# A change to a kernel

A Trainium2 kernel in Tile. Each change is traced through the code before it is run; then its result is given, and at the end why.

## The inputs

From the reference program:

~~~python
D_MODEL = 1024
BATCH = 1
SEQ = 2048
DEPTH = 1
GRID_W = 64
CTX_LEN = 256
SSD_HEAD_DIM = 64
D_SSD = D_MODEL
SSD_HEADS = D_SSD // SSD_HEAD_DIM
D_STATE = 128
D_CONV = 5
CHUNK = 128
D_POOL = D_MODEL
POOL_WINDOWS = (2, 4, 8, 16)
N_POOL_GROUPS = len(POOL_WINDOWS)
POOL_GROUP_DIM = D_POOL // N_POOL_GROUPS
D_MIX = D_SSD + D_POOL
D_XBC = D_SSD + 2 * D_STATE
D_IN_PROJ = D_SSD + D_XBC + 2 * SSD_HEADS + D_POOL
D_FF = ((8 * D_MODEL // 3 + 255) // 256) * 256
DEEPNORM_ALPHA = (2 * DEPTH) ** 0.25
DEEPNORM_BETA = (8 * DEPTH) ** -0.25
LN_EPS = 1e-5
kernel_name = 'hybrid_ssd_pool_deepnorm_dit_block'
_first_inputs = setup_inputs
_narrow_inputs = setup_inputs
~~~

The reference program's inputs, by name, type and shape:

~~~text
x: float32 [1, 2048, 1024]
c: float32 [1, 1024]
ctx: float32 [1, 256, 1024]
c_ctx: float32 [1024]
emb_ln_g: float32 [1024]
emb_ln_b: float32 [1024]
w_ada: float32 [1, 1024, 6144]
b_ada: float32 [1, 6144]
in_proj: float32 [1, 1024, 3360]
conv_w: float32 [1, 5, 1280]
conv_b: float32 [1, 1280]
dt_bias: float32 [1, 2, 16]
a_log: float32 [1, 2, 16]
d_skip: float32 [1, 16]
ssd_norm_g: float32 [1, 1024]
pool_w: float32 [1, 4, 256, 256]
pool_scale: float32 [1, 1024]
w_out: float32 [1, 2048, 1024]
ln1_g: float32 [1, 1024]
ln1_b: float32 [1, 1024]
w_gate: float32 [1, 1024, 2816]
w_up: float32 [1, 1024, 2816]
w_down: float32 [1, 2816, 1024]
ln2_g: float32 [1, 1024]
ln2_b: float32 [1, 1024]
~~~

## The kernel

This version passes the check below. Parts that the changes do not touch are left out, as marked.

~~~python
import math
from contextlib import ExitStack
import concourse.bass as bass
import concourse.tile as tile
from concourse import mybir
from concourse._compat import with_exitstack
F32 = mybir.dt.float32
F32R = mybir.dt.float32r
I32 = mybir.dt.int32
AF = mybir.ActivationFunctionType
ALU = mybir.AluOpType
P = 128
D = 1024
KB = D // P
T = 2048
NCH = T // P
TC = 256
NCC = TC // P
H = 16
HD = 64
DFF = 2816
NFF = DFF // P
EPS = 1e-5
ALPHA = 2.0 ** 0.25
O_X, O_B, O_C, O_DT, O_U = 1024, 2048, 2176, 2304, 2336
WINDOWS = (2, 4, 8, 16)
ROWS, COLS = 32, 64
@with_exitstack
def hybrid_block_kernel(ctx: ExitStack, tc: tile.TileContext, a: dict, out: bass.AP, dbg=None):
    nc = tc.nc
    mult, add, sub, amin = ALU.mult, ALU.add, ALU.subtract, ALU.min
# ... lines 32 to 40 stand in the diff
        return pmm.tile([P, 512], F32, tag="mm", name="mm")
    def ps_tr():
        return ptr.tile([P, 512], F32, tag="tr", name="tr")
    def ps_ss():
        return pss.tile([P, 512], F32, tag="ss", name="ss")
    def load(dst, src):
        nc.sync.dma_start(dst, src)
    def store(dst, src):
        nc.sync.dma_start(dst, src)
    def f32(ap):
        return ap.bitcast(F32)
    def mm(ps, lhsT, rhs, start, stop):
        nc.tensor.matmul(ps, lhsT=lhsT, rhs=rhs, start=start, stop=stop)
    def mm3(ps, lh, ll, rh, rl, nk, first=True, last=True):
        for k in range(nk):
            mm(ps, lh(k), rh(k), first and k == 0, False)
            mm(ps, lh(k), rl(k), False, False)
            mm(ps, ll(k), rh(k), False, last and k == nk - 1)
    def rsqrt(v, n, tag, eng=None):
        eng = eng or nc.vector
        i = small.tile([P, n], I32, tag=tag + "i", name=tag + "i")
        r = small.tile([P, n], F32, tag=tag + "r", name=tag + "r")
# ... lines 63 to 69 stand in the diff
            eng.tensor_tensor(out=r, in0=r, in1=t, op=mult)
        return r
    def ln_stats(x, st, mv):
        nc.vector.bn_stats(out=st[:, 0, :], in_=x[:, 0:512])
        nc.vector.bn_stats(out=st[:, 1, :], in_=x[:, 512:1024])
        nc.vector.bn_aggr(out=mv, in_=st)
    con = cst.tile([P, 6 * P], F32, name="con")
    load(con, a["consts"][:, 0:6 * P])
    ident, m_ui, m_li, m_us, m_ls, m_one = (con[:, i * P:(i + 1) * P] for i in range(6))
    vrow = small.tile([P, P], F32, tag="vrow", name="vrow", bufs=1)
    nc.gpsimd.memset(vrow, 0.0)
    r0 = 0
    for name, n in (("emb_ln_g", 8), ("emb_ln_b", 8), ("ln1_g", 8), ("ln1_b", 8), ("pool_scale", 8),
                    ("ssd_norm_g", 8), ("conv_b", 10), ("conv_w", 50)):
        src = a[name]
# ... lines 85 to 94 left out
    load(hv[:, 32:64], a["a_log"].rearrange("o a b -> (o a b)").partition_broadcast(P))
    load(hv[:, 64:80], a["d_skip"].rearrange("o a -> (o a)").partition_broadcast(P))
    dskip = hv[:, 64:80]
    cvec = small.tile([P, 2, 8], F32, tag="cvec", name="cvec", bufs=1)
    load(cvec[:, 0, :], a["c"].rearrange("o (p k) -> p (o k)", p=P))
    load(cvec[:, 1, :], a["c_ctx"].rearrange("(p k) -> p k", p=P))
    sil = cst.tile([P, 8, 32], F32, name="sil")
    nc.gpsimd.memset(sil, 0.0)
    nc.scalar.activation(out=sil[:, :, 0:2], in_=cvec.rearrange("p r k -> p k r"), func=AF.Silu)
    aneg = cst.tile([P, 32], F32, name="aneg")
    nc.scalar.activation(out=aneg, in_=hv[:, 32:64], func=AF.Exp)
    nc.vector.tensor_scalar(out=aneg, in0=aneg, scalar1=-1.0, scalar2=None, op0=mult)
    xbc_d = dram.tile([T, D + P], F32, name="xbc_d")
# ... lines 108 to 119 stand in the diff
    def ada_rows(g, wpool, kq, bufs):
        brow = wpool.tile([P, 512], F32, tag="brow", name="brow", bufs=1)
        nc.gpsimd.memset(brow, 0.0)
        for q in range(4):
            c0 = g * 2048 + q * 512
            load(brow[32 * q:32 * q + 2, :], b_ada[:, c0:c0 + 512].rearrange("o n -> (o n)").partition_broadcast(2))
        ps = ps_mm()
        for kk in range(0, KB, kq):
            ws = []
            for q in range(4):
                c0 = g * 2048 + q * 512
                w = wpool.tile([P, kq, 512], F32, tag="wada", name="wada", bufs=bufs)
                load(w, w_ada[:, kk:kk + kq, c0:c0 + 512])
                ws.append(w)
            for k in range(kq):
                for q in range(4):
                    mm(ps[32 * q:32 * q + 32, :], sil[:, kk + k, :], ws[q][:, k, :],
                       kk + k == 0, kk + k == KB - 1)
        rows = wpool.tile([P, 512], F32, tag="rows", name="rows", bufs=1)
        nc.vector.tensor_tensor(out=rows, in0=ps, in1=brow, op=add)
        return rows
    def ada_cols(rows, q0, nq, dst):
        pt = ps_tr()
        for b in range(4):
            nc.tensor.transpose(pt[:, b * P:(b + 1) * P], rows[:, b * P:(b + 1) * P], ident)
        view = pt.rearrange("p (b q x) -> p b q x", b=4, q=4)
        for r in range(2):
            nc.vector.tensor_copy(dst[:, r].rearrange("p s (q b) -> p b (s q) ", b=4),
                                  view[:, :, q0:q0 + nq, r])
    mod1 = cst.tile([P, 2, 2, 8], F32, name="mod1")
    modA = cst.tile([P, 2, 8], F32, name="modA")
    modB = cst.tile([P, 2, 8], F32, name="modB")
    stat = cst.tile([P, NCH, 2], F32, name="stat")
    coef_d = dram.tile([P, 5, NCH, 32], F32, name="coef_d")
    hf0 = dram.tile([P, D], F32, name="hf0")
    hb0 = dram.tile([P, D], F32, name="hb0")
    def ln_h(src, nt, t0, r, tp, HT, LT, keep):
        st = small.tile([P, 4, 2, 6], F32, tag="st", name="st")
        mv = small.tile([P, 4, 2], F32, tag="mv", name="mv")
        ve = small.tile([P, 4], F32, tag="ve", name="ve")
        xs = []
        for i in range(nt):
            x = tp.tile([P, D], F32, tag="lnx", name="lnx", bufs=4)
            load(x, src[t0 + i * P:t0 + (i + 1) * P, :])
            ln_stats(x, st[:, i], mv[:, i])
            xs.append(x)
        nc.vector.tensor_scalar(out=ve[:, 0:nt], in0=mv[:, 0:nt, 1], scalar1=EPS, scalar2=None, op0=add)
        rs = rsqrt(ve[:, 0:nt], nt, f"rs{nt}")
        if keep:
            c0 = t0 // P
# ... lines 170 to 185 stand in the diff
        raw = wp.tile([P, KB, P], F32, tag="wraw", name="wraw", bufs=2)
        load(raw, in_proj[:, :, c0:c0 + P])
        wh = wp.tile([P, KB, P], F32R, tag="wh", name="wh", bufs=2)
        wl = wp.tile([P, KB, P], F32R, tag="wl", name="wl", bufs=2)
        nc.scalar.copy(wh, raw)
        nc.gpsimd.tensor_tensor(out=wl, in0=raw, in1=f32(wh), op=sub)
        return wh, wl
    def load_wdt(wp):
        raw = wp.tile([P, KB, 32], F32, tag="dtraw", name="dtraw", bufs=1)
        load(raw, in_proj[:, :, O_DT:O_DT + 32])
        wd = wp.tile([P, KB, P], F32R, tag="wdt", name="wdt", bufs=1)
        nc.vector.memset(f32(wd)[:, :, 64:P], 0.0)
        nc.scalar.copy(wd[:, :, 0:32], raw)
        nc.vector.tensor_tensor(out=wd[:, :, 32:64], in0=raw, in1=f32(wd[:, :, 0:32]), op=sub)
        return wd
    def proj(w, HT, LT, n):
        ps = ps_mm()
        wh, wl = w
        mm3(ps[:, 0:n], lambda k: wh[:, k, :], lambda k: wl[:, k, :], lambda k: HT[:, k, :], lambda k: LT[:, k, :], KB)
        return ps
    def proj_dt(wd, HT, LT, nt, tp, dst):
        n = nt * P
        ps = ps_mm()
# ... lines 209 to 213 left out
        pt = ps_tr()
# ... lines 215 to 222 left out
        bias = hv[:, 0:32].unsqueeze(1).broadcast_to([P, n, 32])
# ... lines 224 to 266 left out
    def heads(ap):
        return ap.rearrange("p (h d) -> p h d", d=HD)
    def bch(ap, n=H, m=HD):
        return ap.unsqueeze(2).broadcast_to([P, n, m])
    def add_state(hn, hp, dec, xw, bt):
        if hp is not None:
            nc.vector.tensor_tensor(out=heads(hn), in0=heads(hp), in1=bch(dec), op=mult)
        for g in range(2):
            ps = ps_ss()
            mm(ps, bt, xw[:, g * 512:(g + 1) * 512], True, True)
            s = slice(g * 512, (g + 1) * 512)
            if hp is not None:
                nc.vector.tensor_tensor(out=hn[:, s], in0=hn[:, s], in1=ps, op=add)
            else:
                nc.vector.tensor_copy(hn[:, s], ps)
# ... lines 282 to 285 left out
    HT = [hpa.tile([P, KB, 512], F32R, name=f"HT{i}") for i in range(2)]
    LT = [hpa.tile([P, KB, 512], F32R, name=f"LT{i}") for i in range(2)]
    sw = ExitStack()
    wp = sw.enter_context(pool("wp", "right"))
    sc = ExitStack()
    cvp = sc.enter_context(pool("cvp", "right"))
    dtv = cvp.tile([P, NCH, 32], F32, name="dtv")
# ... lines 293 to 295 left out
        rows = ada_rows(0, adp, 2, 8)
# ... lines 297 to 309 left out
        wd = load_wdt(cx)
# ... lines 311 to 313 left out
        for blk in (8, 0, 1, 2, 3, 4, 5, 6, 7):
# ... lines 315 to 325 left out
        for dr, order, dst in ((0, (0, 1), hf0), (1, (1, 0), hb0)):
# ... lines 327 to 337 left out
    def conv_main(st, s, ps, blk):
        raw = st.pop("raw", None)
        if raw is None:
            raw = cvp.tile([P, 518], F32, tag="raw", name="raw", bufs=4)
# ... lines 342 to 344 left out
            nxt = cvp.tile([P, 518], F32, tag="raw", name="raw", bufs=4)
# ... lines 346 to 352 left out
        t0 = 512 * s - 2
# ... lines 354 to 358 left out
        pt = ps_tr()
# ... lines 360 to 369 left out
        else:
            nc.scalar.copy(tk, pt.rearrange("p (i x) -> p i x", x=P))
            store(xbc_d[t0:t0 + 512, cols].rearrange("(i p) n -> p i n", p=P), tk)
        if s == 3:
            pe = ps_tr()
            nc.tensor.transpose(pe[0:2, 0:P], cv[:, 512:514], ident)
            te = cvp.tile([2, P], F32, tag="te", name="te", bufs=2)
            nc.scalar.copy(te, pe[0:2, 0:P])
            store(xbc_d[T - 2:T, cols], te)
    wdt = load_wdt(cvp)
    w8, w9 = load_w(wp, O_X + 8 * P), load_w(wp, O_X + 9 * P)
    st8, st9 = {}, {}
    for s in range(4):
        ln_h(x_in, 4, s * 512, 0, lnp, HT[s], LT[s], True)
        proj_dt(wdt, HT[s], LT[s], 4, cvp, dtv[:, 4 * s:4 * s + 4, :])
# ... lines 385 to 398 stand in the diff
            for i, t in enumerate((dtv, acum, eac, wend, cdec)):
                store(coef_d[:, i], t)
            for g in range(4):
                pt = ps_tr()
                nc.tensor.transpose(pt[:, 0:P], acum[:, 4 * g:4 * g + 4, :].rearrange("p c h -> p (c h)"), ident)
# ... lines 404 to 410 stand in the diff
    psct = pl.tile([P, 4 * 96], F32, name="psct")
    load(psct, a["consts"][:, 6 * P:])
    psc = psct.rearrange("p (w x) -> p w x", w=4)
    def pool_block(u, w, ci):
        m = w // 2
        rs, cs = psc[:, ci, 0:32], psc[:, ci, 32:96]
        u3 = u.rearrange("p (r c) -> p r c", c=COLS)
        V = nc.vector
        def buf():
            return pl.tile([P, 3072], F32, tag="T", name="T", bufs=2)
# ... lines 421 to 426 left out
        def tt(o, x, y):
# ... lines 428 to 453 left out
        for lo, hi in ((0, m), (33 - m, 32)):
# ... lines 455 to 461 left out
        while k < w:
            b = buf()
            if 2 * k == w:
                nxt = rowv(b)[:, 0:32]
                tt(nxt, cur[:, :, 8 - m:72 - m], cur[:, :, 8 - m + k:72 - m + k])
            else:
                nxt = colv(b)
                n = 64 + 2 * m - 2 * k
                tt(nxt[:, :, 8 - m:8 - m + n], cur[:, :, 8 - m:8 - m + n], cur[:, :, 8 - m + k:8 - m + k + n])
            cur = nxt
            k *= 2
        for lo, hi in ((0, m), (65 - m, 64)):
            if lo < hi:
# ... lines 475 to 481 stand in the diff
            ps = proj(w, HT[s], LT[s], 512)
            nc.scalar.copy(u[:, s * 512:(s + 1) * 512], ps)
# ... lines 484 to 521 stand in the diff
    nc.vector.scalar_tensor_tensor(out=A2, in0=mod2[:, 0, 1], scalar=1.0, in1=v_l1g, op0=add, op1=mult)
    nc.vector.scalar_tensor_tensor(out=B2, in0=mod2[:, 0, 1], scalar=1.0, in1=v_l1b, op0=add, op1=mult)
    nc.vector.tensor_tensor(out=B2, in0=B2, in1=mod2[:, 0, 0], op=add)
# ... lines 525 to 533 stand in the diff
    with pool("w2p") as w2p:
        g1b = w2p.tile([P, D], F32, name="g1b")
        load(g1b, g_d[0, :].partition_broadcast(P))
        W2H = [w2p.tile([P, D], F32R, name=f"W2H{k}") for k in range(KB)]
        W2L = [w2p.tile([P, D], F32R, name=f"W2L{k}") for k in range(KB)]
        with pool("w2s") as w2s:
            pw = w2s.tile([P, 8, 256], F32, name="pw")
            load(pw, a["pool_w"].rearrange("o g (b p) n -> p (o g b) n", p=P))
            for g in range(4):
# ... lines 543 to 554 left out
                for ob in range(2):
                    pt = ps_tr()
# ... lines 557 to 583 left out
        hb = bp.tile([P, D], F32, tag="hb", name="hb", bufs=2)
        load(hb, hb0)
        for c in range(NCH - 1, -1, -1):
            rows_c = slice(c * P, (c + 1) * P)
            store(hb_d[rows_c, :], hb)
            if c > 0:
                xt = bp.tile([P, D + P], F32, tag="xt", name="xt", bufs=2)
                load(xt, xbc_d[rows_c, :])
                nc.gpsimd.tensor_tensor(out=heads(xt[:, 0:D]), in0=heads(xt[:, 0:D]), in1=bch(wend[:, c, H:2 * H]), op=mult)
                hn = bp.tile([P, D], F32, tag="hb", name="hb", bufs=2)
                add_state(hn, hb, cdec[:, c, H:2 * H], xt[:, 0:D], xt[:, D:D + P])
                hb = hn
            dh, dl = [], []
            for q in range(2):
                d = bp.tile([P, 4, P], F32, tag="d", name="d", bufs=3)
                load(d, dp_d[q * 512:(q + 1) * 512, rows_c].rearrange("(k p) t -> p k t", p=P))
                dh.append(bp.tile([P, 4, P], F32R, tag="dh", name="dh", bufs=3))
                dl.append(bp.tile([P, 4, P], F32R, tag="dl", name="dl", bufs=3))
# ... lines 602 to 608 left out
            for nh in range(2):
                n = slice(nh * 512, (nh + 1) * 512)
                ps = ps_mm()
                mm3(ps, lambda k: dh[k // 4][:, k % 4, :], lambda k: dl[k // 4][:, k % 4, :], lambda k: W2H[k][:, n], lambda k: W2L[k][:, n], KB)
                nc.vector.tensor_tensor(out=x[:, n], in0=x[:, n], in1=ps, op=add)
            store(base_d[rows_c, :], x)
            if c >= NCH - KB:
                k = NCH - 1 - c
                raw = bp.tile([P, D], F32, tag="bx", name="wyraw", bufs=2)
                load(raw, w_out[:, k, :])
                nc.vector.scalar_tensor_tensor(out=raw, in0=raw, scalar=v_ng[:, k:k + 1], in1=g1b, op0=mult, op1=mult)
                nc.scalar.copy(WyH[k], raw)
# ... lines 621 to 711 stand in the diff
            ln_stats(bs, st, mv)
# ... lines 713 to 719 stand in the diff
                    nc.tensor.transpose(pt[:, k * P:(k + 1) * P], bs[:, (4 * g + k) * P:(4 * g + k + 1) * P], ident)
# ... lines 721 to 817 stand in the diff
def _consts():
    import numpy as np
    i = np.arange(P)
    k, m = i[:, None], i[None, :]
    mats = [k == m, k <= m, k >= m, k < m, k > m, np.ones((P, P))]
    c = np.zeros((P, 6 * P + 4 * 96), np.float32)
    for n, t in enumerate(mats):
        c[:, n * P:(n + 1) * P] = t
    for n, w in enumerate(WINDOWS):
# ... lines 827 to 831 left out
def kernel(**inputs):
# ... lines 833 to 836 left out
    arrays, args = {}, {}
    for name in _INS:
        v = np.ascontiguousarray(inputs[name])
        arrays[f"in_{name}"] = v
        args[name] = nc.dram_tensor(f"in_{name}", v.shape, mybir.dt.from_np(v.dtype), kind="ExternalInput").ap()
    arrays["in_consts"] = _consts()
    args["consts"] = nc.dram_tensor("in_consts", arrays["in_consts"].shape, F32, kind="ExternalInput").ap()
# ... lines 844 to 848 left out
~~~

## The check

Each version is built for the chip and then run in the instruction-level simulator with its race detector on. The run must end, and the outputs must be finite and agree with the reference within bounds. A version can fail by a data race, a semaphore race, a deadlock, NaN or inf, wrong values, a read of memory that it has not written, or a refusal by the build. The simulator fills memory that was never written with NaN and refuses most reads of bytes that still belong to an earlier tile. Tile gives a tile its slot at its first write; tiles of one tag take their slots in the order in which the code first writes them, while other ready work may be reordered; a deadlock over slots is found when the kernel is built. The race detector takes semaphore waits and drains, with what follows from them, as order. Queue order serves between TensorE's matmuls and transposes, except in the row-tile case below; on another engine it does not order a compute instruction's write after an earlier compute instruction's read, whatever the distance. It also counts as data races, when nothing orders them, two engines on one PSUM bank and 32-partition quadrant, reads included; two matmuls from different row tiles of one tiling mode into one bank and quadrant; and two Pool instructions in which different Q7 cores both read or both write the same 16 partitions, the cores being counted from each operand's start partition. A wait on an engine's compute instruction covers its earlier compute instructions. Most reads of SBUF or PSUM bytes last written under another tensor's name are refused, padding included.

## Change 1, to the kernel above

~~~diff
--- before.py
+++ after.py
@@ -32,9 +32,10 @@
     dram = ctx.enter_context(tc.tile_pool(name="dram", bufs=1, space=bass.MemoryType.DRAM))
     cst = ctx.enter_context(tc.tile_pool(name="cst", bufs=1))
     small = ctx.enter_context(tc.tile_pool(name="small", bufs=2))
-    pmm = ctx.enter_context(tc.tile_pool(name="pmm", bufs=4, space=bass.MemoryType.PSUM))
-    ptr = ctx.enter_context(tc.tile_pool(name="ptr", bufs=2, space=bass.MemoryType.PSUM))
-    pss = ctx.enter_context(tc.tile_pool(name="pss", bufs=2, space=bass.MemoryType.PSUM))
+    psm = ExitStack()
+    pmm = psm.enter_context(tc.tile_pool(name="pmm", bufs=4, space=bass.MemoryType.PSUM, reuse_waits="tile"))
+    ptr = psm.enter_context(tc.tile_pool(name="ptr", bufs=2, space=bass.MemoryType.PSUM, reuse_waits="tile"))
+    pss = psm.enter_context(tc.tile_pool(name="pss", bufs=2, space=bass.MemoryType.PSUM, reuse_waits="tile"))
     def pool(name, side="left"):
         return tc.tile_pool(name=name, bufs=1, side=side, reuse_waits="tile")
     def ps_mm():
@@ -63,7 +64,7 @@
         t = small.tile([P, n], F32, tag=tag + "t", name=tag + "t")
         nc.vector.tensor_scalar(out=i, in0=v.bitcast(I32), scalar1=1, scalar2=None, op0=ALU.logical_shift_right)
         nc.vector.tensor_scalar(out=r.bitcast(I32), in0=i, scalar1=-1.0, scalar2=float(0x5F3759DF), op0=mult, op1=add)
-        for _ in range(4):
+        for _ in range(3):
             eng.tensor_tensor(out=t, in0=r, in1=r, op=mult)
             eng.tensor_tensor(out=t, in0=t, in1=v, op=mult)
             eng.tensor_scalar(out=t, in0=t, scalar1=-0.5, scalar2=1.5, op0=mult, op1=add)
@@ -108,12 +109,14 @@
     bt_d = dram.tile([P, T], F32, name="bt_d")
     ct_d = dram.tile([P, T], F32, name="ct_d")
     dp_d = dram.tile([D, T], F32, name="dp_d")
-    sz_d = dram.tile([T, D], F32, name="sz_d")
+    sz_d = dram.tile([D, T], F32, name="sz_d")
+    w_d = dram.tile([NCH, P, H * P], F32, name="w_d")
     base_d = dram.tile([T, D], F32, name="base_d")
     hb_d = dram.tile([NCH * P, D], F32, name="hb_d")
     ar_d = dram.tile([NCH, 2, H, P], F32, name="ar_d")
-    ax1_d = dram.tile([T, D], F32, name="ax1_d")
-    h2_d = dram.tile([D, T], F32, name="h2_d")
+    x1_d = dram.tile([T, D], F32, name="x1_d")
+    y_d = dram.tile([2, 7, 512, 512], F32, name="y_d")
+    hid_d = dram.tile([DFF, 2, 2, 512], F32, name="hid_d")
     g_d = dram.tile([2, D], F32, name="g_d")
     w_ada = a["w_ada"].rearrange("o (p k) n -> p (o k) n", p=P)
     b_ada = a["b_ada"]
@@ -170,16 +173,16 @@
             nc.gpsimd.tensor_scalar(out=stat[:, c0:c0 + nt, 0], in0=mv[:, 0:nt, 0], scalar1=1.0, scalar2=0.0, op0=mult, op1=add)
             nc.gpsimd.tensor_scalar(out=stat[:, c0:c0 + nt, 1], in0=rs, scalar1=1.0, scalar2=0.0, op0=mult, op1=add)
         for i in range(nt):
-            nc.vector.tensor_scalar(out=xs[i], in0=xs[i], scalar1=mv[:, i, 0:1], scalar2=rs[:, i:i + 1], op0=sub, op1=mult)
+            nc.gpsimd.tensor_scalar(out=xs[i], in0=xs[i], scalar1=mv[:, i, 0:1], scalar2=rs[:, i:i + 1], op0=sub, op1=mult)
         n = nt * P
         for k in range(KB):
             pt = ps_tr()
             for i in range(nt):
                 nc.tensor.transpose(pt[:, i * P:(i + 1) * P], xs[i][:, k * P:(k + 1) * P], ident)
             h = tp.tile([P, 512], F32, tag="h32", name="h32", bufs=2)
-            nc.vector.tensor_scalar(out=h[:, 0:n], in0=pt[:, 0:n], scalar1=modA[:, r, k:k + 1], scalar2=modB[:, r, k:k + 1], op0=mult, op1=add)
+            nc.scalar.activation(out=h[:, 0:n], in_=pt[:, 0:n], func=AF.Identity, scale=modA[:, r, k:k + 1], bias=modB[:, r, k:k + 1])
             nc.scalar.copy(HT[:, k, :], h[:, 0:n])
-            e = nc.gpsimd if k % 2 else nc.vector
+            e = nc.vector if k % 4 == 3 else nc.gpsimd
             e.tensor_tensor(out=LT[:, k, :], in0=h[:, 0:n], in1=f32(HT[:, k, :]), op=sub)
     in_proj = a["in_proj"].rearrange("o (k p) n -> p (o k) n", p=P)
     def load_w(wp, c0):
@@ -385,14 +388,9 @@
         conv_main(st8, s, proj(w8, HT[s], LT[s], 512), 8)
         conv_main(st9, s, proj(w9, HT[s], LT[s], 512), 9)
     sl.close()
-    sd = ExitStack()
-    dtp = sd.enter_context(pool("dtp", "right"))
-    for blk in range(8):
-        w = load_w(wp, O_X + blk * P)
-        st = {}
-        for s in range(4):
-            conv_main(st, s, proj(w, HT[s], LT[s], 512), blk)
-        if blk == 0:
+    mod2 = cst.tile([P, 2, 2, 8], F32, name="mod2")
+    def dt_stage():
+        with pool("dtp", "right") as dtp:
             acum, eac, wend, cdec = (dtp.tile([P, NCH, 32], F32, name=n) for n in ("acum0", "eac0", "wend0", "cdec0"))
             softplus(dtv, NCH, dtp)
             ssd_coef(dtv, NCH, dtp, acum, eac, wend, cdec)
@@ -404,7 +402,29 @@
                 ar = dtp.tile([P, P], F32, tag="ar", name="ar", bufs=1)
                 nc.scalar.copy(ar, pt[:, 0:P])
                 store(ar_d[4 * g:4 * g + 4].rearrange("c d h i -> (c d h) i"), ar)
-    sd.close()
+    def x_block(blk):
+        w = load_w(wp, O_X + blk * P)
+        st = {}
+        for s in range(4):
+            conv_main(st, s, proj(w, HT[s], LT[s], 512), blk)
+    x_block(0)
+    dt_stage()
+    with pool("zp", "right") as zp:
+        x_block(1)
+        x_block(2)
+        rows = ada_rows(1, zp, 1, 6)
+        for q in range(2):
+            store(g_d[0:1, q * 512:(q + 1) * 512], rows[32 * q:32 * q + 1, :])
+        ada_cols(rows, 2, 2, mod2[:, :, 0:1])
+        x_block(3)
+        x_block(4)
+        rows = ada_rows(2, zp, 1, 6)
+        for q in range(2):
+            store(g_d[1:2, q * 512:(q + 1) * 512], rows[32 * (q + 2):32 * (q + 2) + 1, :])
+        ada_cols(rows, 0, 2, mod2[:, :, 1:2])
+        x_block(5)
+        x_block(6)
+        x_block(7)
     sc.close()
     su = ExitStack()
     pl = su.enter_context(pool("pl", "right"))
@@ -475,7 +495,7 @@
                 nc.gpsimd.tensor_tensor(out=cur[:, :, lo:hi], in0=cur[:, :, lo:hi],
                                         in1=cs[:, lo:hi].unsqueeze(1).broadcast_to([P, ROWS, hi - lo]), op=mult)
         V.scalar_tensor_tensor(out=u3, in0=cur, scalar=1.0 / (w * w), in1=u3, op0=mult, op1=sub)
-    for blk in range(8):
+    for blk in range(7, -1, -1):
         w = load_w(wp, O_U + blk * P)
         u = pl.tile([P, T], F32, tag="u", name="u", bufs=2)
         for s in range(4):
@@ -484,38 +504,47 @@
         pool_block(u, WINDOWS[blk // 2], blk // 2)
         store(dp_d[blk * P:(blk + 1) * P, :], u)
     su.close()
+    def scores(c, kp, acum, dtv):
+        rows_c = slice(c * P, (c + 1) * P)
+        bc = kp.tile([P, 2, P], F32, tag="bc", name="bc", bufs=2)
+        load(bc[:, 0, :], bt_d[:, rows_c])
+        load(bc[:, 1, :], ct_d[:, rows_c])
+        ps = ps_ss()
+        mm(ps[:, 0:P], bc[:, 0, :], bc[:, 1, :], True, True)
+        cb = kp.tile([P, 2, P], F32, tag="cb", name="cb", bufs=2)
+        nc.vector.tensor_tensor(out=cb[:, 0, :], in0=ps[:, 0:P], in1=m_ui, op=mult)
+        nc.vector.tensor_tensor(out=cb[:, 1, :], in0=ps[:, 0:P], in1=m_li, op=mult)
+        for g in range(2):
+            rf = kp.tile([P, 8, P], F32, tag="rf", name="rf", bufs=2)
+            rb = kp.tile([P, 8, P], F32, tag="rb", name="rb", bufs=2)
+            m = kp.tile([P, 8, P], F32, tag="m", name="m", bufs=2)
+            for dr, t in ((0, rf), (1, rb)):
+                load(t.rearrange("p h i -> p (h i)"), ar_d[c, dr, 8 * g:8 * g + 8, :].rearrange("h i -> (h i)").partition_broadcast(P))
+            for hh in range(8):
+                h = 8 * g + hh
+                nc.vector.tensor_scalar(out=rf[:, hh], in0=rf[:, hh], scalar1=acum[:, c, h:h + 1], scalar2=0.0, op0=sub, op1=amin)
+                nc.scalar.activation(out=rb[:, hh], in_=rb[:, hh], func=AF.Relu, bias=acum[:, c, H + h:H + h + 1], scale=-1.0)
+                nc.gpsimd.tensor_scalar(out=m[:, hh], in0=cb[:, 1, :], scalar1=dtv[:, c, H + h:H + h + 1], scalar2=0.0, op0=mult, op1=add)
+            (nc.vector if g else nc.gpsimd).tensor_tensor(out=rf, in0=rf, in1=rb, op=sub)
+            nc.scalar.activation(out=rf, in_=rf, func=AF.Exp)
+            for hh in range(8):
+                h = 8 * g + hh
+                nc.vector.scalar_tensor_tensor(out=m[:, hh], in0=cb[:, 0, :], scalar=dtv[:, c, h:h + 1], in1=m[:, hh], op0=mult, op1=add)
+            nc.vector.tensor_tensor(out=rf, in0=rf, in1=m, op=mult)
+            store(w_d[c, :, g * 1024:(g + 1) * 1024], rf.rearrange("p h i -> p (h i)"))
+    with pool("kp", "right") as kp:
+        cz = kp.tile([P, 2, NCH, 32], F32, name="cz")
+        load(cz, coef_d[:, 0:2])
+        for blk in range(8):
+            w = load_w(wp, blk * P)
+            for s in range(4):
+                ps = proj(w, HT[s], LT[s], 512)
+                sz = kp.tile([P, 512], F32, tag="sz", name="sz", bufs=2)
+                nc.scalar.activation(out=sz, in_=ps, func=AF.Silu)
+                store(sz_d[blk * P:(blk + 1) * P, s * 512:(s + 1) * 512], sz)
+            scores(2 * blk, kp, cz[:, 1], cz[:, 0])
+            scores(2 * blk + 1, kp, cz[:, 1], cz[:, 0])
     sw.close()
-    with pool("zp", "right") as zp:
-        mod2 = cst.tile([P, 2, 2, 8], F32, name="mod2")
-        rows = ada_rows(1, zp, 1, 6)
-        for q in range(2):
-            store(g_d[0:1, q * 512:(q + 1) * 512], rows[32 * q:32 * q + 1, :])
-        ada_cols(rows, 2, 2, mod2[:, :, 0:1])
-        rows = ada_rows(2, zp, 1, 6)
-        for q in range(2):
-            store(g_d[1:2, q * 512:(q + 1) * 512], rows[32 * (q + 2):32 * (q + 2) + 1, :])
-        ada_cols(rows, 0, 2, mod2[:, :, 1:2])
-    ph2z = ExitStack()
-    zp = ph2z.enter_context(pool("zw", "right"))
-    for nh in range(2):
-        wz = []
-        for k in range(KB):
-            raw = zp.tile([P, 512], F32, tag="zraw", name="zraw", bufs=2)
-            load(raw, in_proj[:, k, nh * 512:(nh + 1) * 512])
-            wh = zp.tile([P, 512], F32R, tag="zh", name="zh", bufs=9)
-            wl = zp.tile([P, 512], F32R, tag="zl", name="zl", bufs=9)
-            nc.scalar.copy(wh, raw)
-            nc.gpsimd.tensor_tensor(out=wl, in0=raw, in1=f32(wh), op=sub)
-            wz.append((wh, wl))
-        for c in range(NCH):
-            s, o = c // 4, (c % 4) * P
-            ps = ps_mm()
-            mm3(ps, lambda k: HT[s][:, k, o:o + P], lambda k: LT[s][:, k, o:o + P],
-                lambda k: wz[k][0], lambda k: wz[k][1], KB)
-            sz = zp.tile([P, 512], F32, tag="sz", name="sz", bufs=3)
-            nc.scalar.activation(out=sz, in_=ps, func=AF.Silu)
-            store(sz_d[c * P:(c + 1) * P, nh * 512:(nh + 1) * 512], sz)
-    ph2z.close()
     ph2.close()
     A2 = cst.tile([P, 8], F32, name="A2")
     B2 = cst.tile([P, 8], F32, name="B2")
@@ -525,9 +554,9 @@
     w_out = a["w_out"].rearrange("o (k p) n -> p (o k) n", p=P)
     ph3 = ExitStack()
     cfp = ph3.enter_context(pool("cfp"))
-    coef = cfp.tile([P, 5, NCH, 32], F32, name="coef")
-    load(coef, coef_d)
-    dtv, acum, eac, wend, cdec = (coef[:, i] for i in range(5))
+    coef = cfp.tile([P, 3, NCH, 32], F32, name="coef")
+    load(coef, coef_d[:, 2:5])
+    eac, wend, cdec = (coef[:, i] for i in range(3))
     wyp = ph3.enter_context(pool("wyp"))
     WyH = [wyp.tile([P, D], F32R, name=f"WyH{k}") for k in range(KB)]
     WyL = [wyp.tile([P, D], F32R, name=f"WyL{k}") for k in range(KB)]
@@ -621,91 +650,74 @@
                 nc.vector.tensor_tensor(out=WyL[k], in0=raw, in1=f32(WyH[k]), op=sub)
         sb.close()
     with pool("sp") as sp:
-        l1g = sp.tile([P, D], F32, name="l1g")
-        l1b = sp.tile([P, D], F32, name="l1b")
-        load(l1g, a["ln1_g"].rearrange("o n -> (o n)").partition_broadcast(P))
-        load(l1b, a["ln1_b"].rearrange("o n -> (o n)").partition_broadcast(P))
-        nc.gpsimd.tensor_scalar(out=l1g, in0=l1g, scalar1=ALPHA, scalar2=0.0, op0=mult, op1=add)
-        nc.gpsimd.tensor_scalar(out=l1b, in0=l1b, scalar1=ALPHA, scalar2=0.0, op0=mult, op1=add)
         hf = sp.tile([P, D], F32, tag="hf", name="hf", bufs=2)
         load(hf, hf0)
-        for c in range(NCH):
+        h2e = None
+        def scan_in(c, hf):
             rows_c = slice(c * P, (c + 1) * P)
             xt = sp.tile([P, D + P], F32, tag="xt", name="xt", bufs=2)
             load(xt, xbc_d[rows_c, :])
-            bc = sp.tile([P, 2, P], F32, tag="bc", name="bc", bufs=2)
-            load(bc[:, 0, :], bt_d[:, rows_c])
-            load(bc[:, 1, :], ct_d[:, rows_c])
+            ctk = sp.tile([P, P], F32, tag="ctk", name="ctk", bufs=2)
+            load(ctk, ct_d[:, rows_c])
             hb = sp.tile([P, D], F32, tag="hbp", name="hbp", bufs=2)
             load(hb, hb_d[rows_c, :])
-            sz = sp.tile([P, D], F32, tag="sz", name="sz", bufs=2)
-            load(sz, sz_d[rows_c, :])
-            bs = sp.tile([P, D], F32, tag="bs", name="bs", bufs=2)
-            load(bs, base_d[rows_c, :])
-            ps = ps_ss()
-            mm(ps[:, 0:P], bc[:, 0, :], bc[:, 1, :], True, True)
-            cb = sp.tile([P, 2, P], F32, tag="cb", name="cb", bufs=2)
-            nc.vector.tensor_tensor(out=cb[:, 0, :], in0=ps[:, 0:P], in1=m_ui, op=mult)
-            nc.vector.tensor_tensor(out=cb[:, 1, :], in0=ps[:, 0:P], in1=m_li, op=mult)
-            dx = sp.tile([P, D], F32, tag="dx", name="dx", bufs=1)
-            nc.gpsimd.tensor_tensor(out=heads(dx), in0=heads(xt[:, 0:D]), in1=bch(dskip), op=mult)
-            y = sp.tile([P, D], F32, tag="y", name="y", bufs=1)
+            wt = sp.tile([P, H, P], F32, tag="wt", name="wt", bufs=2)
+            load(wt.rearrange("p h i -> p (h i)"), w_d[c])
+            sz = sp.tile([P, KB, P], F32, tag="sz", name="sz", bufs=2)
+            load(sz, sz_d[:, rows_c].rearrange("(k p) t -> p k t", p=P))
+            t = sp.tile([P, D], F32, tag="t", name="t", bufs=2)
+            nc.gpsimd.tensor_tensor(out=heads(t), in0=heads(xt[:, 0:D]), in1=bch(dskip), op=mult)
             for g in range(2):
                 n = slice(g * 512, (g + 1) * 512)
-                rf = sp.tile([P, 8, P], F32, tag="rf", name="rf", bufs=2)
-                rb = sp.tile([P, 8, P], F32, tag="rb", name="rb", bufs=2)
-                m = sp.tile([P, 8, P], F32, tag="m", name="m", bufs=1)
-                load(rf, ar_d[c, 0, 8 * g:8 * g + 8, :].rearrange("h i -> (h i)").partition_broadcast(P).rearrange("p (h i) -> p h i", i=P))
-                load(rb, ar_d[c, 1, 8 * g:8 * g + 8, :].rearrange("h i -> (h i)").partition_broadcast(P).rearrange("p (h i) -> p h i", i=P))
-                for hh in range(8):
-                    h = 8 * g + hh
-                    nc.vector.tensor_scalar(out=rf[:, hh], in0=rf[:, hh], scalar1=acum[:, c, h:h + 1], scalar2=0.0, op0=sub, op1=amin)
-                    nc.scalar.activation(out=rb[:, hh], in_=rb[:, hh], func=AF.Relu, bias=acum[:, c, H + h:H + h + 1], scale=-1.0)
-                    nc.gpsimd.tensor_scalar(out=m[:, hh], in0=cb[:, 1, :], scalar1=dtv[:, c, H + h:H + h + 1], scalar2=0.0, op0=mult, op1=add)
-                nc.vector.tensor_tensor(out=rf, in0=rf, in1=rb, op=sub)
-                nc.scalar.activation(out=rf, in_=rf, func=AF.Exp)
-                for hh in range(8):
-                    h = 8 * g + hh
-                    nc.vector.scalar_tensor_tensor(out=m[:, hh], in0=cb[:, 0, :], scalar=dtv[:, c, h:h + 1], in1=m[:, hh], op0=mult, op1=add)
-                nc.vector.tensor_tensor(out=rf, in0=rf, in1=m, op=mult)
                 pf, pb = ps_ss(), ps_ss()
-                mm(pf, bc[:, 1, :], hf[:, n], True, True)
-                t1 = sp.tile([P, 512], F32, tag="t1", name="t1", bufs=1)
+                mm(pf, ctk, hf[:, n], True, True)
+                mm(pb, ctk, hb[:, n], True, True)
+                t1 = sp.tile([P, 512], F32, tag="t1", name="t1", bufs=2)
                 nc.vector.tensor_tensor(out=heads(t1), in0=heads(pf), in1=bch(eac[:, c, 8 * g:8 * g + 8], 8), op=mult)
-                mm(pb, bc[:, 1, :], hb[:, n], True, True)
                 t2 = sp.tile([P, 512], F32, tag="t2", name="t2", bufs=1)
                 nc.vector.tensor_tensor(out=heads(t2), in0=heads(pb), in1=bch(eac[:, c, H + 8 * g:H + 8 * g + 8], 8), op=mult)
                 nc.gpsimd.tensor_tensor(out=t1, in0=t1, in1=t2, op=add)
-                nc.gpsimd.tensor_tensor(out=t1, in0=t1, in1=dx[:, n], op=add)
-                pd = ps_ss()
-                for hh in range(8):
-                    mm(pd[:, hh * HD:(hh + 1) * HD], rf[:, hh], xt[:, (8 * g + hh) * HD:(8 * g + hh + 1) * HD], True, True)
-                nc.vector.tensor_tensor(out=y[:, n], in0=t1, in1=pd, op=add)
-                nc.vector.tensor_tensor(out=y[:, n], in0=y[:, n], in1=sz[:, n], op=mult)
+                nc.gpsimd.tensor_tensor(out=t[:, n], in0=t[:, n], in1=t1, op=add)
+            hn = None
             if c < NCH - 1:
-                nc.gpsimd.tensor_tensor(out=heads(xt[:, 0:D]), in0=heads(xt[:, 0:D]), in1=bch(wend[:, c, 0:H]), op=mult)
+                xw = sp.tile([P, D], F32, tag="xw", name="xw", bufs=1)
+                nc.gpsimd.tensor_tensor(out=heads(xw), in0=heads(xt[:, 0:D]), in1=bch(wend[:, c, 0:H]), op=mult)
                 hn = sp.tile([P, D], F32, tag="hf", name="hf", bufs=2)
-                add_state(hn, hf, cdec[:, c, 0:H], xt[:, 0:D], xt[:, D:D + P])
-                hf = hn
-            ss = small.tile([P, 2], F32, tag="ssq", name="ssq")
-            nc.scalar.activation(out=dx, in_=y, func=AF.Square, accum_out=ss[:, 0:1])
-            nc.vector.tensor_scalar(out=ss[:, 1:2], in0=ss[:, 0:1], scalar1=1.0 / D, scalar2=EPS, op0=mult, op1=add)
-            r = rsqrt(ss[:, 1:2], 1, "ry")
-            nc.vector.tensor_scalar(out=y, in0=y, scalar1=r, scalar2=None, op0=mult)
+                add_state(hn, hf, cdec[:, c, 0:H], xw, xt[:, D:D + P])
+            return hn, (xt, wt, sz, t)
+        def scan_y(xt, wt, sz, t):
             yh = sp.tile([P, KB, P], F32R, tag="yh", name="yh", bufs=2)
             yl = sp.tile([P, KB, P], F32R, tag="yl", name="yl", bufs=2)
+            y = sp.tile([P, KB, P], F32, tag="y", name="y", bufs=1)
             for g in range(2):
-                pt = ps_tr()
-                for k in range(4):
-                    nc.tensor.transpose(pt[:, k * P:(k + 1) * P], y[:, (4 * g + k) * P:(4 * g + k + 1) * P], ident)
-                o = yh[:, 4 * g:4 * g + 4, :].rearrange("p k t -> p (k t)")
-                nc.scalar.copy(o, pt)
-                nc.vector.tensor_tensor(out=yl[:, 4 * g:4 * g + 4, :].rearrange("p k t -> p (k t)"), in0=pt, in1=f32(o), op=sub)
+                ps = ps_tr()
+                for q in range(4):
+                    pr = 4 * g + q
+                    o = slice(q * P, (q + 1) * P)
+                    mm(ps[:, o], t[:, pr * P:(pr + 1) * P], ident, True, False)
+                    for e in range(2):
+                        mm(ps[64 * e:64 * e + 64, o], xt[:, pr * P + 64 * e:pr * P + 64 * e + 64], wt[:, 2 * pr + e], False, True)
+                k = slice(4 * g, 4 * g + 4)
+                nc.vector.tensor_tensor(out=y[:, k, :], in0=ps.rearrange("p (k t) -> p k t", t=P), in1=sz[:, k, :], op=mult)
+                nc.scalar.copy(yh[:, k, :], y[:, k, :])
+                nc.gpsimd.tensor_tensor(out=yl[:, k, :], in0=y[:, k, :], in1=f32(yh[:, k, :]), op=sub)
+                nc.scalar.activation(out=y[:, k, :], in_=y[:, k, :], func=AF.Square)
+            sq = sp.tile([P, P], F32, tag="sq", name="sq", bufs=1)
+            nc.vector.tensor_reduce(out=sq, in_=y.rearrange("p k t -> p t k"), axis=mybir.AxisListType.X, op=add)
+            ps = ps_ss()
+            mm(ps[:, 0:2], sq, m_one[:, 0:2], True, True)
+            ve = small.tile([P, 1], F32, tag="ssq", name="ssq")
+            nc.vector.tensor_scalar(out=ve, in0=ps[:, 0:1], scalar1=1.0 / D, scalar2=EPS, op0=mult, op1=add)
+            return yh, yl, rsqrt(ve, 1, "ry")
+        def out_proj(c, yh, yl, r):
+            rows_c = slice(c * P, (c + 1) * P)
+            bs = sp.tile([P, D], F32, tag="bs", name="bs", bufs=3)
+            load(bs, base_d[rows_c, :])
             for nh in range(2):
                 n = slice(nh * 512, (nh + 1) * 512)
                 ps = ps_mm()
                 mm3(ps, lambda k: yh[:, k, :], lambda k: yl[:, k, :], lambda k: WyH[k][:, n], lambda k: WyL[k][:, n], KB)
-                nc.vector.tensor_tensor(out=bs[:, n], in0=bs[:, n], in1=ps, op=add)
+                nc.vector.scalar_tensor_tensor(out=bs[:, n], in0=ps, scalar=r, in1=bs[:, n], op0=mult, op1=add)
             st = small.tile([P, 2, 6], F32, tag="st1", name="st1")
             mv = small.tile([P, 2], F32, tag="mv1", name="mv1")
             ve = small.tile([P, 1], F32, tag="ve1", name="ve1")
@@ -713,7 +725,11 @@
             nc.vector.tensor_scalar(out=ve, in0=mv[:, 1:2], scalar1=EPS, scalar2=None, op0=add)
             r = rsqrt(ve, 1, "r1")
             nc.vector.tensor_scalar(out=bs, in0=bs, scalar1=mv[:, 0:1], scalar2=r, op0=sub, op1=mult)
-            h2 = sp.tile([P, KB, P], F32, tag="h2", name="h2", bufs=1)
+            store(x1_d[rows_c, :], bs)
+            return bs
+        def to_ffn(c, bs):
+            nonlocal h2e
+            h2 = sp.tile([P, KB, P], F32, tag="h2", name="h2", bufs=2)
             for g in range(2):
                 pt = ps_tr()
                 for k in range(4):
@@ -721,97 +737,179 @@
                 for k in range(4):
                     kk = 4 * g + k
                     nc.scalar.activation(out=h2[:, kk, :], in_=pt[:, k * P:(k + 1) * P], func=AF.Identity, bias=B2[:, kk:kk + 1], scale=A2[:, kk:kk + 1])
-            store(h2_d[:, rows_c].rearrange("(k p) t -> p k t", p=P), h2)
-            ax = sp.tile([P, D], F32, tag="ax", name="ax", bufs=1)
-            nc.gpsimd.tensor_tensor(out=ax, in0=bs, in1=l1g, op=mult)
-            nc.gpsimd.tensor_tensor(out=ax, in0=ax, in1=l1b, op=add)
-            store(ax1_d[rows_c, :], ax)
+            half, o = c // 8, slice((c % 8) // 2 * P, (c % 8) // 2 * P + P)
+            def put(op, src):
+                store(y_d[half, op, :, o].rearrange("(k p) t -> p k t", p=P), src)
+            if c % 2 == 0:
+                h2e = h2
+                put(0, h2[:, 0:4])
+                put(1, h2[:, 4:8])
+                return
+            y11, y21, y12, y22 = h2e[:, 0:4], h2e[:, 4:8], h2[:, 0:4], h2[:, 4:8]
+            put(2, y22)
+            tt = [sp.tile([P, 4, P], F32, tag=f"T{i}", name=f"T{i}", bufs=1) for i in range(4)]
+            for i, (x, y) in enumerate(((y12, y11), (y22, tt[0]), (y22, y12), (y21, tt[1]))):
+                nc.vector.tensor_tensor(out=tt[i], in0=x, in1=y, op=sub)
+                put(3 + i, tt[i])
+        pend_o = pend_f = None
+        for c in range(NCH):
+            hf, args = scan_in(c, hf)
+            if pend_f:
+                to_ffn(*pend_f)
+            ys = scan_y(*args)
+            pend_f = None
+            if pend_o:
+                cc = pend_o[0]
+                pend_f = (cc, out_proj(*pend_o))
+            pend_o = (c,) + ys
+        cc = pend_o[0]
+        to_ffn(*pend_f)
+        to_ffn(cc, out_proj(*pend_o))
     ph3.close()
+    psm.close()
+    ps8 = ctx.enter_context(tc.tile_pool(name="ps8", bufs=8, space=bass.MemoryType.PSUM, reuse_waits="tile"))
+    def ps_8():
+        return ps8.tile([P, 512], F32, tag="b", name="b")
     w_gate = a["w_gate"].rearrange("o (k p) n -> p (o k) n", p=P)
     w_up = a["w_up"].rearrange("o (k p) n -> p (o k) n", p=P)
     w_down = a["w_down"].rearrange("o (k p) n -> p (o k) n", p=P)
-    with pool("ff") as fp, pool("fw") as fw:
-        g2b = fp.tile([P, D], F32, name="g2b")
-        l2g = fp.tile([P, D], F32, name="l2g")
-        l2b = fp.tile([P, D], F32, name="l2b")
+    with pool("yp") as yp, pool("fw") as fw:
+        def y_operand(half, op):
+            yh = yp.tile([P, 4, 512], F32R, tag=f"yh{op}", name=f"yh{op}")
+            yl = yp.tile([P, 4, 512], F32R, tag=f"yl{op}", name=f"yl{op}")
+            for k in range(4):
+                raw = fw.tile([P, 512], F32, tag="yraw", name="yraw", bufs=2)
+                load(raw, y_d[half, op, k * P:(k + 1) * P, :])
+                nc.scalar.copy(yh[:, k, :], raw)
+                nc.vector.tensor_tensor(out=yl[:, k, :], in0=raw, in1=f32(yh[:, k, :]), op=sub)
+            return yh, yl
+        def x_split(src, i):
+            h = fw.tile([P, 4, P], F32R, tag="xh", name="xh", bufs=11)
+            l = fw.tile([P, 4, P], F32R, tag="xl", name="xl", bufs=11)
+            nc.scalar.copy(h, src)
+            (nc.vector if i % 3 == 0 else nc.gpsimd).tensor_tensor(out=l, in0=src, in1=f32(h), op=sub)
+            return h, l
+        def product(x, y):
+            ps = ps_8()
+            mm3(ps, lambda k: x[0][:, k, :], lambda k: x[1][:, k, :], lambda k: y[0][:, k, :], lambda k: y[1][:, k, :], 4)
+            return ps
+        def ev():
+            return fw.tile([P, 512], F32, tag="ev", name="ev", bufs=9)
+        def plus(t, ps, o=None):
+            o = t if o is None else o
+            nc.vector.tensor_tensor(out=o, in0=t, in1=ps, op=add)
+            return o
+        def blocks(wsrc, j, Y, use):
+            raw = fw.tile([P, KB, 2 * P], F32, tag="wraw", name="wraw", bufs=2)
+            load(raw, wsrc[:, :, j * P:(j + 2) * P])
+            x11, x12, x21, x22 = raw[:, 0:4, 0:P], raw[:, 4:8, 0:P], raw[:, 0:4, P:2 * P], raw[:, 4:8, P:2 * P]
+            def comb(x, y, op, eng):
+                t = fw.tile([P, 4, P], F32, tag="xs", name="xs", bufs=2)
+                eng.tensor_tensor(out=t, in0=x, in1=y, op=op)
+                return t
+            X11 = x_split(x11, 0)
+            p = product(X11, Y(0))
+            u = ev()
+            nc.scalar.copy(u, p)
+            X12 = x_split(x12, 1)
+            p = product(X12, Y(1))
+            use(0, 0, plus(u, p, ev()))
+            s1 = comb(x21, x22, add, nc.vector)
+            s2 = comb(s1, x11, sub, nc.vector)
+            S2 = x_split(s2, 2)
+            p = product(S2, Y(4))
+            plus(u, p)
+            s3 = comb(x11, x21, sub, nc.gpsimd)
+            S3 = x_split(s3, 3)
+            p = product(S3, Y(5))
+            u3 = plus(u, p, ev())
+            S1 = x_split(s1, 4)
+            p = product(S1, Y(3))
+            use(1, 1, plus(u3, p, ev()))
+            plus(u, p)
+            s4 = comb(x12, s2, sub, nc.gpsimd)
+            S4 = x_split(s4, 5)
+            p = product(S4, Y(2))
+            use(0, 1, plus(u, p))
+            X22 = x_split(x22, 6)
+            p = product(X22, Y(6))
+            use(1, 0, plus(u3, p))
+        for half in range(2):
+            ops = {}
+            def Y(op):
+                if op not in ops:
+                    ops[op] = y_operand(half, op)
+                return ops[op]
+            for j in range(0, NFF, 2):
+                sg = {}
+                def use_gate(i, k, v):
+                    nc.scalar.activation(out=v, in_=v, func=AF.Silu)
+                    sg[i, k] = v
+                def use_up(i, k, v):
+                    t = sg[i, k]
+                    nc.vector.tensor_tensor(out=t, in0=t, in1=v, op=mult)
+                    store(hid_d[(j + i) * P:(j + i + 1) * P, half, k, :], t)
+                blocks(w_gate, j, Y, use_gate)
+                blocks(w_up, j, Y, use_up)
+    with pool("dp") as dp:
+        g2b = dp.tile([P, D], F32, name="g2b")
         load(g2b, g_d[1, :].partition_broadcast(P))
-        load(l2g, a["ln2_g"].rearrange("o n -> (o n)").partition_broadcast(P))
-        load(l2b, a["ln2_b"].rearrange("o n -> (o n)").partition_broadcast(P))
-        for half in range(2):
-            h2H, h2L, acc = [], [], []
-            for tb in range(2):
-                hh = fp.tile([P, KB, 512], F32R, tag=f"h2H{tb}", name=f"h2H{tb}")
-                hl = fp.tile([P, KB, 512], F32R, tag=f"h2L{tb}", name=f"h2L{tb}")
-                t0 = half * 1024 + tb * 512
-                for k in range(KB):
-                    raw = fw.tile([P, 512], F32, tag="h2raw", name="h2raw", bufs=3)
-                    load(raw, h2_d[k * P:(k + 1) * P, t0:t0 + 512])
-                    nc.scalar.copy(hh[:, k, :], raw)
-                    nc.vector.tensor_tensor(out=hl[:, k, :], in0=raw, in1=f32(hh[:, k, :]), op=sub)
-                h2H.append(hh)
-                h2L.append(hl)
-            for t in range(8):
-                ac = fp.tile([P, D], F32, tag=f"acc{t}", name=f"acc{t}")
-                load(ac, ax1_d[half * 1024 + t * P:half * 1024 + (t + 1) * P, :])
-                acc.append(ac)
-            def w_split(src, tag, scaled):
-                raw = fw.tile([P, D], F32, tag="fraw", name="fraw", bufs=3)
-                load(raw.rearrange("p (k n) -> p k n", n=src.shape[-1]) if len(src.shape) == 3 else raw, src)
-                if scaled:
-                    nc.gpsimd.tensor_tensor(out=raw, in0=raw, in1=g2b, op=mult)
-                wh = fw.tile([P, D], F32R, tag=tag + "h", name=tag + "h", bufs=2)
-                wl = fw.tile([P, D], F32R, tag=tag + "l", name=tag + "l", bufs=2)
+        bvec = {}
+        for n in ("ln1_g", "ln1_b", "ln2_g", "ln2_b"):
+            bvec[n] = dp.tile([P, D], F32, name=n + "_t")
+            load(bvec[n], a[n].rearrange("o n -> (o n)").partition_broadcast(P))
+        for n in ("ln1_g", "ln1_b"):
+            nc.gpsimd.tensor_scalar(out=bvec[n], in0=bvec[n], scalar1=ALPHA, scalar2=0.0, op0=mult, op1=add)
+        GR = ((0, 6), (6, 12), (12, 17), (17, 22))
+        y0 = [dp.tile([P, 512], F32, name=f"y0_{c}") for c in range(NCH)]
+        for nh in range(2):
+            n = slice(nh * 512, (nh + 1) * 512)
+            wd = []
+            for k in range(NFF):
+                raw = dp.tile([P, 512], F32, tag="draw", name="draw", bufs=3)
+                load(raw, w_down[:, k, n])
+                nc.gpsimd.tensor_tensor(out=raw, in0=raw, in1=g2b[:, n], op=mult)
+                wh = dp.tile([P, 512], F32R, tag="wdh", name="wdh", bufs=NFF)
+                wl = dp.tile([P, 512], F32R, tag="wdl", name="wdl", bufs=NFF)
                 nc.scalar.copy(wh, raw)
-                nc.gpsimd.tensor_tensor(out=wl, in0=raw, in1=f32(wh), op=sub)
-                return wh, wl
-            def down(j, hid, wd):
-                for t in range(8):
-                    hh, hl = hid[t // 4]
-                    o = slice((t % 4) * P, (t % 4 + 1) * P)
-                    for nh in range(2):
-                        n = slice(nh * 512, (nh + 1) * 512)
-                        ps = ps_mm()
-                        mm3(ps, lambda k: hh[:, o], lambda k: hl[:, o], lambda k: wd[0][:, n], lambda k: wd[1][:, n], 1)
-                        nc.vector.tensor_tensor(out=acc[t][:, n], in0=acc[t][:, n], in1=ps, op=add)
-                    if j == NFF - 1:
-                        final(t)
-            def final(t):
-                x = acc[t]
+                nc.vector.tensor_tensor(out=wl, in0=raw, in1=f32(wh), op=sub)
+                wd.append((wh, wl))
+            for c in range(NCH):
+                half, par, slot = c // 8, c % 2, (c % 8) // 2
+                hh, hl = {}, {}
+                for lo, hi in GR:
+                    raw = dp.tile([P, 6, P], F32, tag="hraw", name="hraw", bufs=3)[:, 0:hi - lo]
+                    load(raw, hid_d[lo * P:hi * P, half, par, slot * P:(slot + 1) * P].rearrange("(k p) t -> p k t", p=P))
+                    th = dp.tile([P, 6, P], F32R, tag="hh", name="hh", bufs=6)[:, 0:hi - lo]
+                    tl = dp.tile([P, 6, P], F32R, tag="hl", name="hl", bufs=6)[:, 0:hi - lo]
+                    nc.scalar.copy(th, raw)
+                    nc.vector.tensor_tensor(out=tl, in0=raw, in1=f32(th), op=sub)
+                    for k in range(lo, hi):
+                        hh[k], hl[k] = th[:, k - lo, :], tl[:, k - lo, :]
+                x1 = dp.tile([P, 512], F32, tag="x1", name="x1", bufs=2)
+                load(x1, x1_d[c * P:(c + 1) * P, n])
+                nc.gpsimd.tensor_tensor(out=x1, in0=x1, in1=bvec["ln1_g"][:, n], op=mult)
+                nc.gpsimd.tensor_tensor(out=x1, in0=x1, in1=bvec["ln1_b"][:, n], op=add)
+                ps = ps_8()
+                mm3(ps, lambda k: hh[k], lambda k: hl[k], lambda k: wd[k][0], lambda k: wd[k][1], NFF)
+                if nh == 0:
+                    nc.vector.tensor_tensor(out=y0[c], in0=x1, in1=ps, op=add)
+                    continue
+                nc.vector.tensor_tensor(out=x1, in0=x1, in1=ps, op=add)
                 st = small.tile([P, 2, 6], F32, tag="st2", name="st2")
                 mv = small.tile([P, 2], F32, tag="mv2", name="mv2")
                 ve = small.tile([P, 1], F32, tag="ve2", name="ve2")
-                ln_stats(x, st, mv)
+                nc.vector.bn_stats(out=st[:, 0, :], in_=y0[c])
+                nc.vector.bn_stats(out=st[:, 1, :], in_=x1)
+                nc.vector.bn_aggr(out=mv, in_=st)
                 nc.vector.tensor_scalar(out=ve, in0=mv[:, 1:2], scalar1=EPS, scalar2=None, op0=add)
                 r = rsqrt(ve, 1, "r2")
-                nc.vector.tensor_scalar(out=x, in0=x, scalar1=mv[:, 0:1], scalar2=r, op0=sub, op1=mult)
-                nc.gpsimd.tensor_tensor(out=x, in0=x, in1=l2g, op=mult)
-                nc.gpsimd.tensor_tensor(out=x, in0=x, in1=l2b, op=add)
-                t0 = half * 1024 + t * P
-                store(out[t0:t0 + P, :], x)
-            pend = None
-            for j in range(NFF):
-                fc = slice(j * P, (j + 1) * P)
-                wg = w_split(w_gate[:, :, fc], "wg", False)
-                wu = w_split(w_up[:, :, fc], "wu", False)
-                wd = w_split(w_down[:, j, :], "wd", True)
-                hid = []
-                for tb in range(2):
-                    pg, pu = ps_ss(), ps_ss()
-                    for ps, w in ((pg, wg), (pu, wu)):
-                        mm3(ps, lambda k: w[0][:, k * P:(k + 1) * P], lambda k: w[1][:, k * P:(k + 1) * P],
-                            lambda k: h2H[tb][:, k, :], lambda k: h2L[tb][:, k, :], KB)
-                    sg = fw.tile([P, 512], F32, tag="sg", name="sg", bufs=2)
-                    nc.scalar.activation(out=sg, in_=pg, func=AF.Silu)
-                    nc.vector.tensor_tensor(out=sg, in0=sg, in1=pu, op=mult)
-                    hh = fw.tile([P, 512], F32R, tag="hh", name="hh", bufs=4)
-                    hl = fw.tile([P, 512], F32R, tag="hl", name="hl", bufs=4)
-                    nc.scalar.copy(hh, sg)
-                    nc.vector.tensor_tensor(out=hl, in0=sg, in1=f32(hh), op=sub)
-                    hid.append((hh, hl))
-                if pend:
-                    down(*pend)
-                pend = (j, hid, wd)
-            down(*pend)
+                for i, x, e in ((0, y0[c], nc.gpsimd), (1, x1, nc.vector)):
+                    m = slice(i * 512, (i + 1) * 512)
+                    nc.vector.tensor_scalar(out=x, in0=x, scalar1=mv[:, 0:1], scalar2=r, op0=sub, op1=mult)
+                    e.tensor_tensor(out=x, in0=x, in1=bvec["ln2_g"][:, m], op=mult)
+                    e.tensor_tensor(out=x, in0=x, in1=bvec["ln2_b"][:, m], op=add)
+                    store(out[c * P:(c + 1) * P, m], x)
 _INS = ['x', 'c', 'ctx', 'c_ctx', 'emb_ln_g', 'emb_ln_b', 'w_ada', 'b_ada', 'in_proj', 'conv_w', 'conv_b',
         'dt_bias', 'a_log', 'd_skip', 'ssd_norm_g', 'pool_w', 'pool_scale', 'w_out', 'ln1_g', 'ln1_b',
         'w_gate', 'w_up', 'w_down', 'ln2_g', 'ln2_b']
~~~

### Trace

1. Hunks in the diff's order.
- PSUM pools move to `psm` with `reuse_waits="tile"`: 4+2+2 banks.
- `rsqrt` takes 3 Newton trips.
- DRAM: `sz_d` becomes [D,T]; `w_d`, `x1_d`, `y_d`, `hid_d` are new.
- `ln_h` moves normalisation to Pool and the affine to ScalarE.
- Conv blocks become `x_block`, with `dt_stage` and `ada_rows` between them (pool `zp`).
- The pool-block loop is reversed.
- `scores` (pool `kp`) writes `w_d`; z is projected channel-major.
- `coef` shrinks to 3 planes.
- The scan becomes `scan_in`, `scan_y`, `out_proj`, `to_ffn`.
- The FFN: `ps8`, seven products per block pair (tags `xh`, `xl`, `xs`, `ev`, `wraw`), then a down pass in `dp`.

2. PSUM. 4+2+2 = 8 banks close with `psm.close()`, before `ps8` takes 8. Every later tile comes from `ps_8()`; the down pass calls no `ps_mm`. This closes.

3. `ln_h`. Does ScalarE's affine have legal operands? It reads PSUM and takes [P,1] scale and bias, computing scale*in+bias, as the old VectorE line did. Pool's normalise reads SBUF `xs[i]`, `mv`, `rs`; no PSUM operand. Closed.

4. `coef`. `coef_d[:, 2:5]` gives eac, wend, cdec in the stored order (dtv, acum, eac, wend, cdec). `cz` loads planes 0:2, and `scores` gets `cz[:, 1]` as acum and `cz[:, 0]` as dtv. The indices agree.

5. `scan_y` bank flags. For q=0, `mm(ps[:, o], t..., ident, True, False)` clears the bank's bits and writes columns 0:128 on all partitions, setting their bits. Then e=0 adds on partitions 0:64 and e=1 on 64:128. For q=1 the start clears the bits again, but q=0's group is already complete and its data stays, as the Trainium skill's PSUM page says that bits are cleared, not data. All these matmuls contract over 128 rows, so there is one row tile and queue order serves. q=3 is the same with columns 384:512. Closed.

6. Scan values. `t.T` gives [channel, token]; `xt` columns at pr*128+64e belong to head 2pr+e, which matches `wt[:, 2*pr+e]`. `sq` summed over partitions by `m_one` gives a [token] column, so `r` is per token, and `scalar_tensor_tensor` computes ps*r + base. Correct.

7. Scan pipeline slots. `yh` has 2 buffers: chunk 0 is read in trip 1 after chunk 1 is written; chunk 2 is written in trip 2, after chunk 0's reads. `ry` tiles have 2 likewise. `bs` has 3 and at most two are live. `h2` has 2: c=0 and c=1 are live together, and c=2 follows c=1's reads. The tail handles 14 then 15. No slot cycle here.

8. Product algebra. Operands: 0 = y11, 1 = y21, 2 = y22, 3 = y12−y11, 4 = y22−T0, 5 = y22−y12, 6 = y21−T1. With s1 = x21+x22, s2 = s1−x11, s3 = x11−x21, s4 = x12−s2 this is the Winograd form with the last operand's sign turned, and `use(1, 0, plus(u3, p))` adds accordingly. The result is right.

9. `ev`, bufs=9. One call of `blocks` makes u, the (0,0) tile, u3 and the (1,1) tile: 4. Gate's 4 and up's 4 make 8. The tenth, in the next j, takes the slot of a tile whose last use is earlier in the code. Closed.

10. `xs`, bufs=2. Lines: `t = fw.tile([P, 4, P], F32, tag="xs", name="xs", bufs=2)`. In code order:
- `s1 = comb(x21, x22, add, nc.vector)`: first write, slot 0.
- `s2 = comb(s1, x11, sub, nc.vector)`: slot 1.
- `S2 = x_split(s2, 2)` reads s2.
- `s3 = comb(x11, x21, sub, nc.gpsimd)`: needs a third slot, or one freed.
Who still reads s1 and s2? s1 is read by `S1 = x_split(s1, 4)`, and s2 by `s4 = comb(x12, s2, sub, nc.gpsimd)`; both stand after s3.

11. Can s1 be freed first by reordering? Its last reads are `nc.scalar.copy(h, src)` and the subtraction after it, inside `x_split(s1, 4)`. That copy is the first write of an `xh` tile. The preceding `xh` tile in code order is that of `S3 = x_split(s3, 3)`, whose first write reads s3. Tiles of one tag are first written in code order, so S1's `xh` waits for S3's `xh`, which waits for s3, which waits for the slot that s1 holds. The 11 slots of `xh` do not help, because the block is the order, not the space.

12. Can s2 be freed instead? Its last reader is s4's write, itself an `xs` tile after s3 in the same tag. s4 cannot be written before s3. So neither slot comes free: s3 waits on s1 or s2, and both wait on s3. This happens in the very first call, `blocks(w_gate, 0, ...)`, on every schedule, since no earlier `xs` tile or other tag offers a way out.

13. Remaining places. `fw` and `yp`: yraw 4, xh 22, xl 22, ev 18, wraw 16, xs 4, yp 112 KiB, total 198 KiB, beside `cst` and `small`, some of whose tiles are left out, so the full sum cannot be formed. The down pass: `hid_d` is indexed [row, half, parity, column], with parity c%2 and slot (c%8)//2, agreeing with `use_up`'s k and `to_ffn`'s slot. `wdh` with NFF=22 buffers is all live per nh, and the second nh refills as chunk 15 ends. Nothing there.

14. Weighing: the cycle on `xs` is certain and is met when the kernel is built, before any run could show a value or race. The only rival is a space refusal that the printed lines do not establish. The forecast is a deadlock over slots in `blocks`, where three `xs` tiles must be live at once and two slots exist.

Verdict before the run: it deadlocks (chance of passing: 3 in 100).

### Result

The version deadlocked.

~~~text
DeadlockException: Deadlock detected!
Tile xs_12187 (needed by I-12188, InstTensorTensor from kernel.py::808) is waiting for a slot of tag 'xs' (without tag= or offset=, a tile's tag is its name) of pool 'fw' (bufs=2); all of that tag's slots are held by xs_12147, xs_12149.
Tile wraw_12490 (needed by I-12491, InstDMACopy from kernel.py::48) is waiting for a slot of tag 'wraw' (without tag= or offset=, a tile's tag is its name) of pool 'fw' (bufs=2); all of that tag's slots are held by wraw_12070, wraw_12341.
Tile yraw_15446 (needed by I-15447, InstDMACopy from kernel.py::48) is waiting for a slot of tag 'yraw' (without tag= or offset=, a tile's tag is its name) of pool 'fw' (bufs=2); all of that tag's slots are held by yraw_15438, yraw_15442.
Tile yh0_15436 (needed by I-15440, InstTensorCopy from kernel.py::783) is waiting for a slot of tag 'yh0' (without tag= or offset=, a tile's tag is its name) of pool 'yp' (bufs=1); all of that tag's slots are held by yh0_12076.
If the tiles on a line above must be live at the same time, raise bufs= for their tag or give some of them another tag.
  line 943, in kernel: with tile.TileContext(nc) as tc:
~~~

## Trying a fix

Steps 10 to 12 found it: xs_12187 is the `s3` tile, and xs_12147 and xs_12149 are `s1` and `s2`. Splitting `s1` before `s3` frees its slot. A third buffer would break the cycle too, but adds 2 KiB to 198, which may not fit.

~~~diff
--- before.py
+++ after.py
@@ -820,9 +820,9 @@
             p = product(S2, Y(4))
             plus(u, p)
+            S1 = x_split(s1, 4)
             s3 = comb(x11, x21, sub, nc.gpsimd)
             S3 = x_split(s3, 3)
             p = product(S3, Y(5))
             u3 = plus(u, p, ev())
-            S1 = x_split(s1, 4)
             p = product(S1, Y(3))
             use(1, 1, plus(u3, p, ev()))
~~~

`s3` takes the slot of `s1` once S1 is split; `s4` takes that of `s3` while `s2` stays live, so two `xs` slots suffice. S1's `xh` and `xl` tiles live longer, but a call makes seven of each and eleven slots exist. Products and pool sizes are unchanged. The other three waits queue behind `blocks`. What remains is a space refusal beside the left-out `cst` tiles, or a race or value fault that the deadlock hid. Chance of passing: 83 in 100.

The patched version passed the check.

The run confirms that ordering the split of `s1` before `s3` removes the deadlock, and that the 198 KiB for `fw` and `yp` fits with the left-out tiles; the patched version was not run on a chip. The patch cures the fault for the check. It keeps both `xs` slots and the seven products, and gives up only that S1's `xh` and `xl` tiles are held longer. The printed lines show no other place to mend.

## Why change 1 failed

The rule that decides the case comes from the check's text: tiles of one tag are first written in the order in which the code writes them. A slot can therefore be freed only when its tile's accesses do not themselves stand behind the waiting tile, whether in its own tag, as `s4` does, or in another, as the `xh` tile of `S1` does. Before the change there was no `xs` tag and no `blocks`, so no such chain existed.

On a chip. The build stops while the instructions are being ordered, so no program exists and nothing reaches a chip.

The trace in hindsight. The forecast was right. Steps 10 to 12 decided it, and the message confirms the held pair. Recounted and holding: step 9's 4 `ev` tiles per call, 8 over gate and up against 9 slots, and step 13's 86 KiB for `fw` plus 112 KiB for `yp`, 198 KiB. Step 13 left the full sum open because parts of `cst` and `small` are left out; the patched version has the same tiles and passed, which settles the space doubt. The runs showed no second fault.

To carry over. When a chain of temporaries shares one tag with few slots, list the last access of each tile, and check that no access that must finish to free a slot stands, by the order of its own or another tag, behind the tile that needs that slot.
